# A change to a kernel

A Trainium2 kernel in Tile for eight cores. Each change is traced through the code before it is run; then its result is given, and at the end why.

## The inputs

From the reference program:

~~~python
D_MODEL = 1024
BATCH = 1
SEQ = 256
DEPTH = 2
MIX_WIDTH = D_MODEL
POOL_WIDTH = MIX_WIDTH // 2
POOL_WINDOWS = (2, 4, 8, 16)
N_POOL_GROUPS = len(POOL_WINDOWS)
POOL_GROUP = POOL_WIDTH // N_POOL_GROUPS
ATTN_WIDTH = MIX_WIDTH - POOL_WIDTH
HEAD_DIM = 64
N_HEADS = ATTN_WIDTH // HEAD_DIM
N_KV_HEADS = 2
GQA_GROUP = N_HEADS // N_KV_HEADS
WINDOW = 128
BLOCK = 128
Q_OFF = POOL_WIDTH
K_OFF = Q_OFF + N_HEADS * HEAD_DIM
V_OFF = K_OFF + N_KV_HEADS * HEAD_DIM
IN_WIDTH = V_OFF + N_KV_HEADS * HEAD_DIM
N_KEYS = 128
N_EXPERTS = N_KEYS * N_KEYS
PEER_HEADS = 8
PEER_TOPK = 16
D_KEY = 256
D_HALF = D_KEY // 2
PEER_CHUNK = 128
RMS_EPS = 1e-6
N_MOD = 6
kernel_name = "hybrid_pool_swa_peer_adaln_trunk"
_drawn_inputs = setup_float32
def setup_float32(seed: int = 0) -> dict:
    key = jax.random.key(0)
    ks = jax.random.split(key, 20)
    f32 = jnp.float32
    nrm = lambda k, shape, s: jax.random.normal(k, shape, f32) * s
    return {
        "x": nrm(ks[0], (BATCH, SEQ, D_MODEL), 1.0),
        "c": nrm(ks[1], (BATCH, D_MODEL), 1.0),
        "w_ada": nrm(ks[2], (DEPTH, D_MODEL, N_MOD * D_MODEL), 0.5 * D_MODEL ** -0.5),
        "b_ada": nrm(ks[3], (DEPTH, N_MOD * D_MODEL), 0.02),
        "norm1_g": 1.0 + nrm(ks[4], (DEPTH, D_MODEL), 0.05),
        "norm2_g": 1.0 + nrm(ks[5], (DEPTH, D_MODEL), 0.05),
        "w_in": nrm(ks[6], (DEPTH, D_MODEL, IN_WIDTH), D_MODEL ** -0.5),
        "pool_w": nrm(ks[7], (DEPTH, N_POOL_GROUPS, POOL_GROUP, POOL_GROUP), POOL_GROUP ** -0.5),
        "pool_scale": 1.0 + nrm(ks[8], (DEPTH, POOL_WIDTH), 0.1),
        "q_norm_g": 1.0 + nrm(ks[9], (DEPTH, HEAD_DIM), 0.05),
        "k_norm_g": 1.0 + nrm(ks[10], (DEPTH, HEAD_DIM), 0.05),
        "attn_sinks": nrm(ks[11], (DEPTH, N_HEADS), 0.5),
        "mix_norm_g": 1.0 + nrm(ks[12], (DEPTH, MIX_WIDTH), 0.05),
        "w_out": nrm(ks[13], (DEPTH, MIX_WIDTH, D_MODEL), MIX_WIDTH ** -0.5),
        "peer_wq": nrm(ks[14], (DEPTH, D_MODEL, PEER_HEADS * D_KEY), D_MODEL ** -0.5),
        "peer_subkeys": nrm(ks[15], (DEPTH, 2, N_KEYS, D_HALF), D_HALF ** -0.5),
        "peer_u": nrm(ks[16], (DEPTH, N_EXPERTS, D_MODEL), D_MODEL ** -0.5),
        "peer_v": nrm(ks[17], (DEPTH, N_EXPERTS, D_MODEL), PEER_HEADS ** -0.5),
    }
def setup_float32(seed=0):
    import zlib
    import numpy as np
    out = dict(_drawn_inputs(seed))
    spreads = {}
    factors = {'norm2_g': 3.08, 'q_norm_g': 5.081, 'k_norm_g': 5.027, 'attn_sinks': 8.0}
    for name, (base, spread) in spreads.items():
        noise = np.random.default_rng([zlib.crc32(name.encode()), seed]).standard_normal(out[name].shape)
        drawn = base * np.exp(spread * noise) if base else spread * noise
        out[name] = __import__('jax').numpy.asarray(drawn.astype(out[name].dtype))
    for name, factor in factors.items():
        out[name] = (out[name] * factor).astype(out[name].dtype)
    return out
def setup_inputs():
    return {k: jnp.asarray(v).astype(jnp.bfloat16) for k, v in setup_float32(0).items()}
~~~

## The kernel

This version passes the check below. Parts that the changes do not touch are left out, as marked.

~~~python
import numpy as np
from concourse import mybir
import concourse.bass as bass
AF = mybir.ActivationFunctionType
ALU = mybir.AluOpType
AX = mybir.AxisListType
BF = mybir.dt.bfloat16
F32 = mybir.dt.float32
F16 = mybir.dt.float16
U32 = mybir.dt.uint32
GROUP = [list(range(8))]
EPS = 1e-6
CORES = ("core_a", "core_b", "hbm")
WINDOWS = (2, 4, 8, 16)
NT = 16
def input_shard_spec():
    return {
        "w_ada": (None, None, CORES),
        "b_ada": (None, CORES),
        "peer_wq": (None, None, CORES),
        "peer_u": (None, CORES, None),
        "peer_v": (None, CORES, None),
    }
def bf16_np(a):
    import ml_dtypes
    return np.ascontiguousarray(a).astype(ml_dtypes.bfloat16)
def tables():
    p = np.arange(128)
    a = np.zeros((128, 258), np.float32)
    a[:, 0:128] = np.eye(128)
    a[:, 128:256] = 1.0
    a[:, 256:258] = p[:, None] // 64 == np.arange(2)[None, :]
    b = np.zeros((8, 128, 648), np.float32)
    b[:, :, 384:392] = p[:, None] // NT == np.arange(8)[None, :]
    inv = np.zeros((8, 4, 2, NT), np.float32)
    key = np.arange(256)
    for r in range(8):
        for hh in range(2):
            for q in range(128):
                h, t = q // NT, 128 * hh + NT * r + q % NT
                dist = t - key
                ok = (dist >= 0) & (dist < 128)
                row = np.where(ok, -(2.0 ** -(h + 1)) * dist, -1e30)
                if hh == 0:
                    b[r, q, 0:128] = row[0:128]
                else:
                    b[r, q, 128:384] = row
            for g, w in enumerate(WINDOWS):
                for t in range(NT):
                    inv[r, g, hh, t] = 1.0 / min(128 * hh + NT * r + t + 1, w)
    hi = bf16_np(inv).astype(np.float32)
    b[:, :, 392:520] = hi.reshape(8, 1, 128)
    b[:, :, 520:648] = (inv - hi).reshape(8, 1, 128)
    c = np.zeros((128, 1280 + 720), np.float32)
    c[:, 0:256] = np.repeat(np.arange(16), 16)
    c[:, 256:1280] = np.repeat(np.arange(128), 8)
    for v in range(3):
        for k in range(16):
            c[16 * v + k, 1280 + 240 * v + 112 + k] = 1.0
    return bf16_np(a), bf16_np(b.reshape(8 * 128, 648)), bf16_np(c)
def run(*gens):
    live = [g if isinstance(g, tuple) else (g, 1) for g in gens]
    while live:
        nxt = []
        for g, n in live:
            done = False
            for _ in range(n):
                try:
                    next(g)
                except StopIteration:
                    done = True
                    break
            if not done:
                nxt.append((g, n))
        live = nxt
def kernel(tc, ins, outs):
    nc = tc.nc
    out = outs[0]
    a_np, b_np, c_np = tables()
    a_d = nc.inline_tensor(a_np, name="a_tab")
    b_d = nc.inline_tensor(b_np, name="b_tab")
    c_d = nc.inline_tensor(c_np, name="c_tab")
    pid = nc.partition_id()
    with (
# ... lines 85 to 91 left out
    ):
        V_, S_, P_, T_ = nc.vector, nc.scalar, nc.gpsimd, nc.tensor
        rowsA = cp.tile([20, 128], BF, name="rowsA")
        rowsB = cp.tile([60, 128], BF, name="rowsB")
        ld = ld2 = nc.sync.dma_start
        epsc = cp.tile([128, 1], F32, name="epsc")
# ... lines 98 to 101 left out
        cst = cp.tile([128, 258], BF, name="cst")
        ld(cst[:], a_d[:])
        def load_rows():
            ld2(rowsB[0:16, :], ins["norm1_g"].rearrange("l (r f) -> (l r) f", f=128))
            ld2(rowsB[16:32, :], ins["norm2_g"].rearrange("l (r f) -> (l r) f", f=128))
            for l in range(2):
                ld2(rowsB[32 + 8 * l:36 + 8 * l, :], ins["mix_norm_g"][l, 0:512].rearrange("(r f) -> r f", f=128))
                ld2(
                    rowsB[36 + 8 * l:40 + 8 * l, :].rearrange("h (g d) -> h g d", g=2),
                    ins["mix_norm_g"][l, 512:1024].rearrange("(g h d) -> h g d", g=2, h=4),
                )
            ld2(rowsB[48:56, :], ins["pool_scale"].rearrange("l (r f) -> (l r) f", f=128))
            for k, nm in enumerate(("q_norm_g", "k_norm_g")):
                ld2(rowsB[56 + 2 * k:58 + 2 * k, :].rearrange("l (g d) -> l g d", g=2),
                    ins[nm][:, :].unsqueeze(1).broadcast_to([2, 2, 64]))
        xall = sp.tile([128, 2, 1024], BF, name="xall", tag="Gr0")
        xown = sp.tile([32, 1024], BF, name="xown", tag="s20")
        tab = cp.tile([128, 648], BF, name="tab")
        tabc = cp.tile([128, 2000], BF, name="tabc")
        sinks = cp.tile([1, 16], BF, name="sinks")
        wada, w_in, w_out, wq, vw, subk, pw, uT = {}, {}, {}, {}, {}, {}, {}, {}
        recent = []
        def big(dst, src):
            d = ld(dst, src)
            recent.append(d.ins.name)
            if len(recent) > 4:
                tc.add_manual_dep(d.ins, recent[-5], mybir.DependencyInfo(
                    mybir.DependencyClass.Sync, mybir.DependencyReason.DATA), reason="few loads in flight")
        def load_ada(l):
            wada[l] = wp.tile([128, 8, 768], BF, name="ada", tag=("vw", "ada1")[l])
            for i in range(2):
                (ld if l == 0 else big)(wada[l][:, 4 * i:4 * i + 4, :],
                    ins["w_ada"][l, 512 * i:512 * i + 512].rearrange("(c p) n -> p c n", p=128))
        def load_win(l):
            w_in[l] = wp.tile([128, 8, 1280], BF, name="w_in")
            for i in range(8):
                big(w_in[l][:, i, :], ins["w_in"][l, 128 * i:128 * i + 128])
        def load_wout(l):
            pw[l] = wp.tile([128, 4, 128], BF, name="pw")
            big(pw[l][:], ins["pool_w"][l].rearrange("g c d -> c g d"))
            w_out[l] = wp.tile([128, 8, 1024], BF, name="w_out")
            for i in range(4):
                big(w_out[l][:, i, :], ins["w_out"][l, 128 * i:128 * i + 128])
            for g in range(2):
                for i in range(2):
                    big(w_out[l][g * 64:(g + 1) * 64, 4 + 2 * i:6 + 2 * i, :],
                        ins["w_out"][l, 512 + g * 256 + 128 * i:640 + g * 256 + 128 * i].rearrange("(h d) n -> d h n", d=64))
        def load_wq(l):
            subk[l] = wp.tile([128, 2, 128], BF, name="subk")
            big(subk[l][:], ins["peer_subkeys"][l].rearrange("p n d -> n p d"))
            wq[l] = wp.tile([128, 8, 256], BF, name="wq")
            big(wq[l][:], ins["peer_wq"][l].rearrange("(c p) n -> p c n", p=128))
        def load_v(l):
            vw[l] = wp.tile([128, 16, 1024], BF, name="vw", tag="vw")
            for i in range(16):
                big(vw[l][:, i, :], ins["peer_v"][l, 128 * i:128 * i + 128])
        def load_u(l):
            uT[l] = [wp.tile([128, 1024], BF, name=f"uT{j}") for j in range(16)]
            for j in range(16):
                big(uT[l][j][:], ins["peer_u"][l, 128 * j:128 * j + 128])
        def U(l):
            for j in range(16):
                pt = psT.tile([128, 1024], BF, name="pt")
                for c in range(8):
                    T_.transpose(pt[:, 128 * c:128 * c + 128], uT[l][j][:, 128 * c:128 * c + 128], ident)
                if j % 3 == 2:
                    V_.tensor_copy(uT[l][j][:], pt[:])
                else:
                    S_.copy(uT[l][j][:], pt[:])
                yield
# ... lines 172 to 174 left out
        bias = tab[:, 0:384]
        hm = tab[:, 384:392]
        iotaI = tabc[:, 0:256].rearrange("p (i k) -> p i k", k=16)
# ... lines 178 to 183 left out
        load_win(0)
        ld2(tab[:], b_d[bass.ds(pid * 128, 128), :])
        ld2(sinks[:], ins["attn_sinks"].rearrange("l h -> (l h)")[None, :])
        load_wout(0)
        load_wq(0)
        big(tabc[:], c_d[:])
        load_u(0)
        load_ada(1)
        id16t = cp.tile([128, 128], F16, name="id16")
        V_.tensor_copy(id16t[:], ident)
        id16 = id16t[:]
        sm = cp.tile([128, 20], F32, name="sm")
        pt = psT.tile([128, 1024], BF, name="pt")
        T_.transpose(pt[:, 0:20], rowsA[:, :], ident[0:20, 0:20])
        V_.tensor_copy(sm[:], pt[:, 0:20])
        cond = cp.tile([128, 8], F16, name="cond")
        ce = cp.tile([128, 8], F32, name="ce")
# ... lines 201 to 205 left out
        smB = cp.tile([128, 60], F32, name="smB")
        qkg = cp.tile([128, 2], F32, name="qkg")
        def small_rows():
            pt = psT.tile([128, 1024], BF, name="pt")
            T_.transpose(pt[:, 0:60], rowsB[:, :], ident[0:60, 0:60])
            V_.tensor_copy(smB[:], pt[:, 0:60])
            V_.scalar_tensor_tensor(qkg[:], smB[:, 56:58], 0.125, smB[:, 58:60], op0=ALU.mult, op1=ALU.mult)
# ... lines 213 to 216 left out
        def rsqrt(dst, src, scale, key):
            n = 1
            for s_ in dst.shape[1:]:
                n *= s_
            tmp = sp.tile([128, n], F32, name=f"rs{n}_{key}")
            S_.activation(tmp[:], src, AF.Ln, bias=epsc[:], scale=scale)
            S_.activation(dst, tmp[:], AF.Exp, scale=-0.5)
        def exchange(dst, dst_ap, src_ap, stream, **kw):
            with tc.collective(replica_groups=GROUP, shared_outs=[dst], sems=1, stream=stream) as cc:
                (recv,) = cc.sems
                n = cc.remote_dma_broadcast_einops(dst_ap, src_ap, remote_sem=recv, **kw)
                cc.wait_inc(recv, n, acquire=[dst])
        GATHER = dict(repeat="R p f -> S p R f")
        A2A = dict(rearrange="R p S f -> S p R f")
        mod = {}
        def do_mod(l):
            pm = psG.tile([128, 512], F32, name="pg")
            for m in range(6):
                for k in range(8):
                    T_.matmul(pm[:, m:m + 1], wada[l][:, k, m * 128:(m + 1) * 128], cond[:, k:k + 1],
                              start=(k == 0), stop=(k == 7))
            if l == 0:
                small_rows()
            mown = cp.tile([128, 6], F32, name=f"mown{l}")
            V_.tensor_add(mown[:], pm[:, 0:6], sm[:, 8 + 6 * l:14 + 6 * l])
            md = cp.tile([128, 8, 6], F32, name=f"mod{l}")
            exchange(md[:], md[:], mown[:], "mod", **GATHER)
            mf = md[:].rearrange("p r f -> p (r f)")
            A1 = cp.tile([128, 8], F32, name=f"A1_{l}")
            A2 = cp.tile([128, 8], F32, name=f"A2_{l}")
            V_.scalar_tensor_tensor(A1[:], mf[:, 8:16], 1.0, n1g(l), op0=ALU.add, op1=ALU.mult)
            V_.scalar_tensor_tensor(A2[:], mf[:, 32:40], 1.0, n2g(l), op0=ALU.add, op1=ALU.mult)
            mod[l] = dict(B1=mf[:, 0:8], A1=A1[:], g1=mf[:, 16:24], B2=mf[:, 24:32], A2=A2[:], g2=mf[:, 40:48])
            yield
        def bc(ap, n):
            return ap.unsqueeze(2).broadcast_to([128, ap.shape[1], n])
        H = [dict(), dict()]
        qz = cp.tile([128, 2, 2, 4, NT], F16, name="qz")
        sqz = cp.tile([128, 2, 2, 4, NT], BF, name="sqz")
        P_.memset(qz[:], 0.0)
        P_.memset(sqz[:], 0.0)
        def new_hz(hh):
            hz = sp.tile([128, 9, 8, NT], F16, name=f"hz{hh}", tag=f"hx{hh}")
            H[hh]["hz"] = hz
            return hz
        def tables_for(name):
            S_.preload_act_table_set(name)
        E = mybir.EngineType
        ssq = cp.tile([128, 2], F32, name="ssq")
        rx = cp.tile([128, 2], F32, name="rx")
        xn = sp.tile([128, 2, 1024], F16, name="xn", tag="ge0")
# ... lines 268 to 273 left out
        pt = psT.tile([128, 1024], BF, name="pt")
        for c in range(8):
            T_.transpose(pt[:, 32 * c:32 * c + 32], xown[:, 128 * c:128 * c + 128], ident[0:32, 0:32])
        x0 = sp.tile([128, 8, 2, NT], F32, name="x0")
        V_.tensor_copy(x0[:].rearrange("p c h t -> p (c h t)"), pt[:, 0:256])
        inv = cp.tile([128, 4, 2, NT], F32, name="inv")
        sinkr = cp.tile([128, 2], F32, name="sinkr")
        scs = {}
        for hh in range(2):
            scs[hh] = cp.tile([128, 257], F32, name=f"sc{hh}")
        def sinks_prep():
            P_.tensor_add(inv[:].rearrange("p g a t -> p (g a t)"), tab[:, 392:520], tab[:, 520:648])
            pg = psG.tile([128, 512], F32, name="pg")
            T_.matmul(pg[:, 0:16], ones[0:1, :], sinks[:], start=True, stop=True)
            sinkp = cp.tile([128, 2, 8], F32, name="sinkp")
            V_.tensor_mul(sinkp[:], pg[:, 0:16].rearrange("p (a h) -> p a h", h=8),
                          hm.unsqueeze(1).broadcast_to([128, 2, 8]))
            V_.reduce_sum(sinkr[:], sinkp[:], axis=AX.X)
        def h_first(hh):
            hz = new_hz(hh)
            pt = psT.tile([128, 1024], F16, name="pt")
            for c in range(8):
                T_.transpose(pt[:, 128 * c:128 * c + 128], xn[:, hh, c * 128:(c + 1) * 128], id16)
            for c in range(8):
                src = pt[:, 128 * c:128 * c + 128].rearrange("p (r t) -> p r t", t=NT)
                if hh == 0:
                    V_.tensor_scalar(hz[:, 1:9, c, :], src, mod[0]["A1"][:, c:c + 1], mod[0]["B1"][:, c:c + 1],
                                     op0=ALU.mult, op1=ALU.add)
                else:
                    S_.activation(hz[:, 1:9, c, :], src, AF.Identity, bias=mod[0]["B1"][:, c:c + 1],
                                  scale=mod[0]["A1"][:, c:c + 1])
            yield
        def norm_mod(xt, A, B, hs_out, key, bank):
            n = xt.shape[2]
            tk = 0 if key == "b" else key
            sq = sp.tile([128, 8, n], BF, name=f"sq{key}", tag=f"sq{tk}")
            S_.activation(sq[:], xt, AF.Square)
            xa = sp.tile([128, 8, n], F32, name=f"xa{key}", tag=f"xa{tk}")
# ... lines 312 to 316 left out
            r = sp.tile([128, n], F32, name=f"rstd{key}", tag=f"rstd{tk}")
# ... lines 318 to 323 left out
        KT, VT = {}, {}
        def M(l, hs):
            nh, a, W = len(hs), hs[0], w_in[l]
            N = NT * nh
# ... lines 328 to 330 left out
            def bank():
                turn[0] += 1
                if nh == 2 and turn[0] % 2:
                    return psA.tile([128, 512], F32, name="pa")
                return psG.tile([128, 512], F32, name="pg")
            hw = sp.tile([128, 8, nh, 2, NT], F16, name=f"hw{key}", tag=f"hw{tk}")
            for i, hh in enumerate(hs):
                hz = H[hh]["hz"]
                if hh == 0:
                    P_.memset(hz[:, 0], 0.0)
                    edge = sp.tile([128, 8, NT], F16, name="edge")
# ... lines 342 to 351 left out
            sqk = sp.tile([128, 128 * nh], BF, name=f"sqk{key}", tag=f"sqk{tk}")
# ... lines 353 to 371 left out
            rr = sp.tile([128, 3 * nh], F32, name=f"rr{key}", tag=f"rr{tk}")
            rsqrt(rr[:], b2[:, 0:3 * nh], 1.0 / 64, key)
            kraw = sp.tile([128, 128 * nh], F16, name=f"kraw{key}", tag=f"kraw{tk}")
# ... lines 375 to 380 left out
            pT = sp.tile([128, 4, nh, 32], F32, name=f"pT{key}", tag="pT")
            S_.copy(pT[:].rearrange("p g i t -> p (g i t)"), b3[:, 256:256 + 8 * N])
            a2 = sp.tile([128, 4, nh, 32], F32, name=f"a2{key}", tag="a2")
            a4 = sp.tile([128, 4, nh, 32], F32, name=f"a4{key}", tag="a4")
# ... lines 385 to 390 left out
            pooled = sp.tile([128, 4, nh, NT], F16, name=f"pooled{key}", tag=f"pooled{tk}")
            P_.tensor_sub(pooled[:], a4[:, :, :, 16:32], pT[:, :, :, 16:32])
            yield
            rkb = sp.tile([128, 2 * nh, 64], F16, name=f"rkb{key}", tag=f"rkb{tk}")
# ... lines 395 to 398 left out
            kt_ = sp.tile([128, 128 * nh], F16, name=f"KT{key}", tag=f"KT{tk}")
            V_.tensor_mul(kt_[:], kraw[:], b2[:, 128:128 + 128 * nh])
            for i, hh in enumerate(hs):
                for c in range(8):
                    T_.matmul(b3[:, 128 * i:128 * i + 128], W[:, c, 1152:1280], H[hh]["hz"][:, 1:9, c, :],
                              start=(c == 0), stop=(c == 7))
            vT = sp.tile([128, 128 * nh], F16, name=f"vT{key}", tag=f"vT{tk}")
            S_.copy(vT[:], b3[:, 0:128 * nh])
            for i, hh in enumerate(hs):
# ... lines 408 to 411 left out
            for hh in hs:
                for kh in range(hh + 1):
                    T_.matmul(b4[:, off[hh] + 128 * kh:off[hh] + 128 * kh + 128], qz[:, hh].rearrange("p g h t -> p (g h t)"),
                              KT[kh], start=True, stop=True)
            nmx, den, prs = {}, {}, {}
            for hh in hs:
# ... lines 418 to 421 left out
                nmx[hh] = sp.tile([128, 1], F32, name=f"nmx{hh}")
                V_.tensor_reduce(nmx[hh][:], sc[:, 0:nk + 1], axis=AX.X, op=ALU.max, negate=True)
                prs[hh] = sp.tile([128, 257], F16, name=f"pr{hh}")
                den[hh] = sp.tile([128, 1], F32, name=f"den{hh}")
                S_.activation(prs[hh][:, 0:nk + 1], sc[:, 0:nk + 1], AF.Exp, bias=nmx[hh][:], accum_out=den[hh][:])
                yield
            pt = psT.tile([128, 1024], F16, name="pt")
            for i in range(nh):
                T_.transpose(pt[:, 128 * i:128 * i + 128], vT[:, 128 * i:128 * i + 128], id16)
            vt_ = sp.tile([128, 128 * nh], F16, name=f"VT{key}", tag=f"VT{tk}")
# ... lines 432 to 435 left out
            pt = psT.tile([128, 1024], F16, name="pt")
            prT = sp.tile([128, 128 * (2 * nh - 1 + (a if nh == 1 else 0))], F16, name=f"prT{key}", tag=f"prT{tk}")
# ... lines 438 to 448 left out
            y = sp.tile([128, 8, nh, NT], F32, name=f"y{key}", tag=f"y{tk}")
# ... lines 450 to 463 left out
            ysq = sp.tile([128, 8, N], BF, name=f"ysq{key}", tag=f"ysq{tk}")
# ... lines 465 to 470 left out
            ry = sp.tile([128, 2 * N], F32, name=f"ry{key}", tag=f"ry{tk}")
            rsqrt(ry[:], b5[:, 384:384 + 2 * N], 1.0 / 512, key)
            yn = sp.tile([128, 8, N], F16, name=f"yn{key}", tag=f"yn{tk}")
# ... lines 474 to 481 left out
            x1 = sp.tile([128, 8, nh, NT], F32, name=f"x1{key}")
# ... lines 483 to 489 left out
            h2 = {hh: sp.tile([128, 8, NT], F16, name=f"h2{hh}") for hh in hs}
            yield from norm_mod(x1f, mod[l]["A2"], mod[l]["B2"], [h2[hh][:] for hh in hs], key, bank)
            for hh in hs:
                h2a = sp.tile([128, 8, 8, NT], F16, name=f"h2a{hh}", tag=f"hx{hh}")
                exchange(h2a[:], h2a[:].rearrange("p r c t -> p r (c t)"), h2[hh][:].rearrange("p c t -> p (c t)"), f"q{hh}", **GATHER)
                H[hh]["h2a"] = h2a
        def subkeys(l):
            pt = psT.tile([128, 1024], BF, name="pt")
            for p in range(2):
                T_.transpose(pt[:, 128 * p:128 * p + 128], subk[l][:, p, :], ident)
            subT = sp.tile([128, 256], BF, name="subT")
            S_.copy(subT[:], pt[:, 0:256])
            subk[l] = subT
            yield
        def Q(l, hh):
            s = H[hh]
            pq = psT.tile([128, 512], F32, name="pq", tag="pt")
            for p in range(2):
                for c in range(8):
                    T_.matmul(pq[:, 128 * p:128 * p + 128], wq[l][:, c, 128 * p:128 * p + 128], s["h2a"][:, :, c, :],
                              start=(c == 0), stop=(c == 7))
            qb = sp.tile([128, 2, 128], F16, name=f"qb{hh}")
            S_.copy(qb[:].rearrange("p q t -> p (q t)"), pq[:, 0:256])
            yield
            pS = psT.tile([128, 512], F32, name="pS", tag="pt")
            for p in range(2):
                T_.matmul(pS[:, 128 * p:128 * p + 128], qb[:, p], subk[l][:, 128 * p:128 * p + 128], start=True, stop=True)
            sS = sp.tile([128, 256], F32, name=f"sS{hh}")
            S_.copy(sS[:], pS[:, 0:256])
            s["sS"] = sS
            yield
        def Ra(l, hh):
            s = H[hh]
            sS = s["sS"]
            tv = sp.tile([128, 2, 16], F32, name=f"tv{hh}")
            ti = sp.tile([128, 2, 16], U32, name=f"ti{hh}")
            s2 = sp.tile([128, 256], F32, name=f"s2{hh}", tag=f"s2{hh}")
            for p in range(2):
                src, rep = sS[:, 128 * p:128 * p + 128], s2[:, 128 * p:128 * p + 128]
                V_.max(tv[:, p, 0:8], src)
                V_.max_index(ti[:, p, 0:8], tv[:, p, 0:8], src)
                yield
                V_.match_replace(rep, tv[:, p, 0:8], src, -1e30)
                V_.max(tv[:, p, 8:16], rep)
                yield
                V_.max_index(ti[:, p, 8:16], tv[:, p, 8:16], rep)
            tif = sp.tile([128, 2, 16], F16, name=f"tif{hh}")
            S_.copy(tif[:], ti[:])
            cand = sp.tile([128, 256], F32, name=f"cand{hh}", tag=f"cand{hh}")
            V_.tensor_add(cand[:].rearrange("p (i j) -> p i j", i=16),
                          tv[:, 0, :].unsqueeze(2).broadcast_to([128, 16, 16]),
                          tv[:, 1, :].unsqueeze(1).broadcast_to([128, 16, 16]))
            yield
            bv = sp.tile([128, 16], F32, name=f"bv{hh}")
            bj = sp.tile([128, 16], U32, name=f"bj{hh}")
            c2 = sp.tile([128, 256], F32, name=f"c2{hh}", tag=f"s2{hh}")
            V_.max(bv[:, 0:8], cand[:])
            V_.match_replace(c2[:], bv[:, 0:8], cand[:], -1e30)
            yield
            V_.max(bv[:, 8:16], c2[:])
            nb = sp.tile([128, 1], F32, name=f"nb{hh}")
            gs = sp.tile([128, 1], F32, name=f"gs{hh}")
            V_.tensor_scalar_mul(nb[:], bv[:, 0:1], -1.0 if (l, hh) == (1, 0) else -0.5)
            pk = sp.tile([128, 3, 16], F16, name=f"pk{hh}")
            th = sp.tile([128, 2, 16], F32, name=f"th{hh}")
            if (l, hh) == (1, 0):
                S_.activation(th[:, 0, :], bv[:], AF.Exp, bias=nb[:])
            else:
                S_.activation(th[:, 0, :], bv[:], AF.Tanh, bias=nb[:], scale=0.5)
            yield
            V_.max_index(bj[:, 0:8], bv[:, 0:8], cand[:])
            V_.max_index(bj[:, 8:16], bv[:, 8:16], c2[:])
            yield
            ku = sp.tile([128, 2, 16], U32, name=f"ku{hh}")
            V_.tensor_single_scalar(ku[:, 0, :], bj[:], 4, op=ALU.logical_shift_right)
            V_.tensor_single_scalar(ku[:, 1, :], bj[:], 15, op=ALU.bitwise_and)
            kf = sp.tile([128, 2, 16], F16, name=f"kf{hh}")
            V_.tensor_copy(kf[:], ku[:])
            yield
            L = sp.tile([128, 2, 16, 16], F16, name=f"L{hh}", tag=f"cand{hh}")
            for p in range(2):
                V_.tensor_tensor(L[:, p], kf[:, p, :].unsqueeze(1).broadcast_to([128, 16, 16]), iotaI, op=ALU.is_equal)
                V_.tensor_mul(L[:, p], L[:, p], tif[:, p, :].unsqueeze(2).broadcast_to([128, 16, 16]))
                yield
            with nc.allow_low_precision("indices below 128 are exact"):
                V_.reduce_sum(pk[:, 0:2, :], L[:].rearrange("p q i k -> p q k i"), axis=AX.X)
            if (l, hh) != (1, 0):
                V_.tensor_scalar(th[:, 1, :], th[:, 0, :], -1.0, 1.0, op0=ALU.mult, op1=ALU.add)
                V_.reciprocal(th[:, 1, :], th[:, 1, :])
                V_.scalar_tensor_tensor(th[:, 0, :], th[:, 0, :], 1.0, th[:, 1, :], op0=ALU.add, op1=ALU.mult)
            V_.reduce_sum(gs[:], th[:, 0, :], axis=AX.X)
            V_.reciprocal(gs[:], gs[:])
            V_.tensor_scalar_mul(pk[:, 2, :], th[:, 0, :], gs[:])
            yield
            pt = psT.tile([128, 1024], F16, name="pt")
            T_.transpose(pt[0:48, 0:128], pk[:].rearrange("p a k -> p (a k)"), id16)
            pkS = sp.tile([48, 128], F16, name=f"pkS{hh}")
            V_.tensor_copy(pkS[:], pt[0:48, 0:128])
            pkR = sp.tile([48, 8, NT], F16, name=f"pkR{hh}")
            exchange(pkR[:], pkR[:], pkS[:].rearrange("p (s t) -> p s t", t=NT), f"k{hh}", **A2A)
            s["pkR"] = pkR
            yield
        def Rb(l, hh):
            s = H[hh]
            pkR = s["pkR"]
            pX = psT.tile([128, 512], F32, name="pX", tag="pt")
            for v in range(3):
                for h in range(8):
                    o = 1280 + 240 * v + 112 - 16 * h
                    T_.matmul(pX[:, NT * v:NT * v + NT], tabc[0:48, o:o + 128], pkR[:, h, :], start=(h == 0), stop=(h == 7))
            pkT = sp.tile([128, 3, NT], F16, name=f"pkT{hh}")
            V_.tensor_copy(pkT[:].rearrange("p a t -> p (a t)"), pX[:, 0:3 * NT])
            yield
            Gs = sp.tile([128, 128, NT], F16, name=f"Gs{hh}", tag=f"Gs{hh}")
            for b in range(2):
                oh1 = sp.tile([128, 128, 8], F16, name="oh1", bufs=2)
                oh2 = sp.tile([128, 128, 8], F16, name="oh2", bufs=2)
                tb = lambda a: pkT[:, a, 8 * b:8 * b + 8].unsqueeze(1).broadcast_to([128, 128, 8])
                V_.tensor_tensor(oh1[:], iotaB, tb(0), op=ALU.is_equal)
                yield
                V_.tensor_tensor(oh2[:], iotaB, tb(1), op=ALU.is_equal)
                yield
                P_.tensor_mul(oh1[:], oh1[:], tb(2))
                for bb in range(2):
                    pG = psO.tile([128, 512], F32, name="po")
                    for q in range(4):
                        t = 4 * bb + q
                        T_.matmul(pG[:, 128 * q:128 * q + 128], oh2[:, :, t], oh1[:, :, t], start=True, stop=True)
                    t0 = 8 * b + 4 * bb
                    S_.copy(Gs[:, :, t0:t0 + 4], pG[:].rearrange("p (q n) -> p n q", q=4))
                yield
            Gr = sp.tile([128, 8, 16, NT], F16, name=f"Gr{hh}")
            exchange(Gr[:], Gr[:].rearrange("p r i t -> p r (i t)"), Gs[:].rearrange("p (s i) t -> p s (i t)", i=16),
                     f"g{hh}", **A2A)
            s["Gr"] = Gr
            yield
        def A(l, hh):
            s = H[hh]
            ge = sp.tile([128, 16, 128], F16, name=f"ge{hh}", tag=f"ge{hh}")
            for jj in range(4):
                pa = psA.tile([128, 512], F32, name="pa")
                for q in range(4):
                    for c in range(8):
                        T_.matmul(pa[:, 128 * q:128 * q + 128], uT[l][4 * jj + q][:, 128 * c:128 * c + 128], s["h2a"][:, :, c, :],
                                  start=(c == 0), stop=(c == 7))
                    yield
                S_.activation(ge[:, 4 * jj:4 * jj + 4, :].rearrange("p j t -> p (j t)"), pa[:], AF.Gelu)
            s["ge"] = ge
            yield
        def O(l, hh):
            s = H[hh]
            ge = s["ge"]
            for i in range(4):
                gv = ge[:, 4 * i:4 * i + 4, :].rearrange("p j (r t) -> p j r t", t=NT)
                V_.tensor_mul(gv, gv, s["Gr"][:, :, 4 * i:4 * i + 4, :].rearrange("p r j t -> p j r t"))
            oS = sp.tile([128, 8, 8, NT], F16, name=f"oS{hh}", tag=f"Gs{hh}")
            for cq in range(2):
                po = psO.tile([128, 512], F32, name="po")
                for q in range(4):
                    c = 4 * cq + q
                    for j in range(16):
                        T_.matmul(po[:, 128 * q:128 * q + 128], vw[l][:, j, 128 * c:128 * c + 128], ge[:, j, :],
                                  start=(j == 0), stop=(j == 15))
                    if q < 3:
                        yield
                dst = oS[:, :, 4 * cq:4 * cq + 4, :].rearrange("p s c t -> p c s t")
                src = po[:].rearrange("p (c s t) -> p c s t", c=4, t=NT)
                if cq == 0:
                    S_.copy(dst, src)
                else:
                    V_.tensor_copy(dst, src)
                yield
            oR = sp.tile([128, 8, 8, NT], F16, name=f"oR{hh}", tag=f"hx{hh}")
            exchange(oR[:], oR[:].rearrange("p r c t -> p r (c t)"), oS[:].rearrange("p s c t -> p s (c t)"), f"o{hh}", **A2A)
            s["oR"] = oR
            yield
        def N(l, hh):
            s = H[hh]
            oR = s["oR"]
            pf = psO.tile([128, 512], F32, name="po")
            for r in range(8):
                T_.matmul(pf[:, 0:128], id16, oR[:, r].rearrange("p c t -> p (c t)"), start=(r == 0), stop=(r == 7))
            x2 = sp.tile([128, 8, NT], F32, name=f"x2{hh}")
            V_.tensor_mul(x2[:], pf[:, 0:128].rearrange("p (c t) -> p c t", c=8), bc(mod[l]["g2"], NT))
            V_.tensor_add(x2[:], x2[:], s["x1"])
            s["x"] = x2[:]
            yield
            if l == 0:
                hn = sp.tile([128, 8, NT], F16, name=f"hn{hh}")
                yield from norm_mod(x2[:], mod[1]["A1"], mod[1]["B1"], [hn[:]], hh, lambda: psA.tile([128, 512], F32, name="pa"))
                hz = new_hz(hh)
                exchange(hz[:, 1:9], hz[:, 1:9].rearrange("p r c t -> p r (c t)"), hn[:].rearrange("p c t -> p (c t)"),
                         f"h{hh}", **GATHER)
            else:
                xb = sp.tile([128, 8, NT], BF, name=f"xb{hh}")
                V_.tensor_copy(xb[:], x2[:])
                pt = psT.tile([128, 1024], BF, name="pt")
                for c in range(8):
                    T_.transpose(pt[0:NT, 128 * c:128 * c + 128], xb[:, c, :], ident)
                xo = sp.tile([NT, 1024], BF, name="xo", tag=f"xo{hh}")
                V_.tensor_copy(xo[:], pt[0:NT, :])
                s["xo"] = xo
                fin = wp.tile([NT, 8, 1024], BF, name=f"fin{hh}", tag=("w_in", "w_out")[hh])
                exchange(fin[:], fin[:], xo[:], f"h{hh}", **GATHER)
                ld(out[0, 128 * hh:128 * hh + 128].rearrange("(r p) d -> p r d", p=NT), fin[:])
            yield
        LNEXP, GELU = "natural_log_exp_and_others", "gelu_and_others"
        with tc.manual_schedule(engines={E.PE, E.Activation, E.DVE}):
            run(do_mod(0))
            run(h_first(0))
            run(h_first(1))
            sinks_prep()
            run(M(0, (0, 1)), late(U(0), 7))
            tables_for(GELU)
            run(subkeys(0))
            run(Q(0, 0))
            run(Q(0, 1))
# ... lines 707 to 710 left out
            run((Ra(0, 0), 2), late(Ra(0, 1), 3), (chain(A(0, 0), do_mod(1), A(0, 1)), 3))
            load_u(1)
            u1 = U(1)
            run(Rb(0, 0), late(Rb(0, 1), 2), first(u1, 8))
            tables_for(LNEXP)
            run(O(0, 0))
            run(O(0, 1), late(N(0, 0), 5), u1)
            load_v(1)
            run(subkeys(1))
            run(M(1, (0,)), late(N(0, 1), 5))
            run(Q(1, 0))
            run(M(1, (1,)), Ra(1, 0))
            tables_for(GELU)
            run((chain(A(1, 0), A(1, 1)), 2), late(chain(Q(1, 1), Ra(1, 1)), 2), late(Rb(1, 0), 1))
            run(Rb(1, 1))
            tables_for(LNEXP)
            run(O(1, 0))
            run(O(1, 1), late(N(1, 0), 5))
            run(N(1, 1))
def first(gen, n):
    for _ in range(n):
        next(gen)
        yield
def late(gen, n):
    for _ in range(n):
        yield
    yield from gen
def chain(*gens):
    for g in gens:
        yield from g
~~~

## The check

Each version is built for the chip and then run in the instruction-level simulator with its race detector on. The run must end, and the outputs must be finite and agree with the reference within bounds. A version can fail by a data race, a semaphore race, a deadlock, NaN or inf, wrong values, a read of memory that it has not written, or a refusal by the build. The simulator fills memory that was never written with NaN and refuses most reads of bytes that still belong to an earlier tile. Tile gives a tile its slot at its first write; tiles of one tag take their slots in the order in which the code first writes them, while other ready work may be reordered; a deadlock over slots is found when the kernel is built. The race detector takes semaphore waits and drains, with what follows from them, as order. Queue order serves between TensorE's matmuls and transposes, except in the row-tile case below; on another engine it does not order a compute instruction's write after an earlier compute instruction's read, whatever the distance. It also counts as data races, when nothing orders them, two engines on one PSUM bank and 32-partition quadrant, reads included; two matmuls from different row tiles of one tiling mode into one bank and quadrant; and two Pool instructions in which different Q7 cores both read or both write the same 16 partitions, the cores being counted from each operand's start partition. A wait on an engine's compute instruction covers its earlier compute instructions. Most reads of SBUF or PSUM bytes last written under another tensor's name are refused, padding included.

## Change 1, to the kernel above

~~~diff
--- before.py
+++ after.py
@@ -24,6 +24,8 @@
 def bf16_np(a):
     import ml_dtypes
     return np.ascontiguousarray(a).astype(ml_dtypes.bfloat16)
+PAIRS = ([(0, j) for j in range(16)] + [(1, j) for j in range(8)] + [(i, j) for i in (2, 3) for j in range(5)]
+         + [(i, j) for i in range(4, 8) for j in range(3)] + [(i, 0) for i in range(8, 16)])
 def tables():
     p = np.arange(128)
     a = np.zeros((128, 258), np.float32)
@@ -52,34 +54,32 @@
     b[:, :, 392:520] = hi.reshape(8, 1, 128)
     b[:, :, 520:648] = (inv - hi).reshape(8, 1, 128)
     c = np.zeros((128, 1280 + 720), np.float32)
-    c[:, 0:256] = np.repeat(np.arange(16), 16)
+    c[:, 0:256] = 15 - np.repeat(np.arange(16), 16)
     c[:, 256:1280] = np.repeat(np.arange(128), 8)
     for v in range(3):
         for k in range(16):
             c[16 * v + k, 1280 + 240 * v + 112 + k] = 1.0
-    return bf16_np(a), bf16_np(b.reshape(8 * 128, 648)), bf16_np(c)
+    d = np.zeros((128, 312), np.uint32)
+    d[:, 0:256] = 127 - np.arange(256) % 128
+    d[:, 256:310] = [255 - (16 * i + j) for i, j in PAIRS]
+    return bf16_np(a), bf16_np(b.reshape(8 * 128, 648)), bf16_np(c), d
 def run(*gens):
-    live = [g if isinstance(g, tuple) else (g, 1) for g in gens]
+    live = [[g[1], n, g[0], g[2]] for n, g in enumerate(gens)]
     while live:
-        nxt = []
-        for g, n in live:
-            done = False
-            for _ in range(n):
-                try:
-                    next(g)
-                except StopIteration:
-                    done = True
-                    break
-            if not done:
-                nxt.append((g, n))
-        live = nxt
+        item = min(live, key=lambda x: x[:2])
+        try:
+            dt = next(item[2])
+            item[0] += item[3] if dt is None else dt
+        except StopIteration:
+            live.remove(item)
 def kernel(tc, ins, outs):
     nc = tc.nc
     out = outs[0]
-    a_np, b_np, c_np = tables()
+    a_np, b_np, c_np, d_np = tables()
     a_d = nc.inline_tensor(a_np, name="a_tab")
     b_d = nc.inline_tensor(b_np, name="b_tab")
     c_d = nc.inline_tensor(c_np, name="c_tab")
+    d_d = nc.inline_tensor(d_np, name="d_tab")
     pid = nc.partition_id()
     with (
         tc.sbuf_pool(name="const", bufs=1) as cp,
@@ -118,6 +118,7 @@
         xown = sp.tile([32, 1024], BF, name="xown", tag="s20")
         tab = cp.tile([128, 648], BF, name="tab")
         tabc = cp.tile([128, 2000], BF, name="tabc")
+        tabd = cp.tile([128, 312], U32, name="tabd")
         sinks = cp.tile([1, 16], BF, name="sinks")
         wada, w_in, w_out, wq, vw, subk, pw, uT = {}, {}, {}, {}, {}, {}, {}, {}
         recent = []
@@ -181,12 +182,13 @@
         for k in range(2):
             ld(xown[NT * k:NT * k + NT, :], ins["x"][0, bass.ds(pid * NT + 128 * k, NT), :])
         load_rows()
+        ld(tab[:], b_d[bass.ds(pid * 128, 128), :])
+        ld(sinks[:], ins["attn_sinks"].rearrange("l h -> (l h)")[None, :])
         load_win(0)
-        ld2(tab[:], b_d[bass.ds(pid * 128, 128), :])
-        ld2(sinks[:], ins["attn_sinks"].rearrange("l h -> (l h)")[None, :])
         load_wout(0)
         load_wq(0)
         big(tabc[:], c_d[:])
+        big(tabd[:], d_d[:])
         load_u(0)
         load_ada(1)
         id16t = cp.tile([128, 128], F16, name="id16")
@@ -241,6 +243,7 @@
             V_.tensor_add(mown[:], pm[:, 0:6], sm[:, 8 + 6 * l:14 + 6 * l])
             md = cp.tile([128, 8, 6], F32, name=f"mod{l}")
             exchange(md[:], md[:], mown[:], "mod", **GATHER)
+            yield
             mf = md[:].rearrange("p r f -> p (r f)")
             A1 = cp.tile([128, 8], F32, name=f"A1_{l}")
             A2 = cp.tile([128, 8], F32, name=f"A2_{l}")
@@ -289,6 +292,7 @@
             V_.tensor_mul(sinkp[:], pg[:, 0:16].rearrange("p (a h) -> p a h", h=8),
                           hm.unsqueeze(1).broadcast_to([128, 2, 8]))
             V_.reduce_sum(sinkr[:], sinkp[:], axis=AX.X)
+            yield
         def h_first(hh):
             hz = new_hz(hh)
             pt = psT.tile([128, 1024], F16, name="pt")
@@ -399,12 +403,6 @@
             kt_ = sp.tile([128, 128 * nh], F16, name=f"KT{key}", tag=f"KT{tk}")
             V_.tensor_mul(kt_[:], kraw[:], b2[:, 128:128 + 128 * nh])
             for i, hh in enumerate(hs):
-                for c in range(8):
-                    T_.matmul(b3[:, 128 * i:128 * i + 128], W[:, c, 1152:1280], H[hh]["hz"][:, 1:9, c, :],
-                              start=(c == 0), stop=(c == 7))
-            vT = sp.tile([128, 128 * nh], F16, name=f"vT{key}", tag=f"vT{tk}")
-            S_.copy(vT[:], b3[:, 0:128 * nh])
-            for i, hh in enumerate(hs):
                 KT[hh] = kt_[:, 128 * i:128 * i + 128]
             yield
             b4 = bank()
@@ -413,6 +411,12 @@
                 for kh in range(hh + 1):
                     T_.matmul(b4[:, off[hh] + 128 * kh:off[hh] + 128 * kh + 128], qz[:, hh].rearrange("p g h t -> p (g h t)"),
                               KT[kh], start=True, stop=True)
+            for i, hh in enumerate(hs):
+                for c in range(8):
+                    T_.matmul(b3[:, 128 * i:128 * i + 128], W[:, c, 1152:1280], H[hh]["hz"][:, 1:9, c, :],
+                              start=(c == 0), stop=(c == 7))
+            vT = sp.tile([128, 128 * nh], F16, name=f"vT{key}", tag=f"vT{tk}")
+            S_.copy(vT[:], b3[:, 0:128 * nh])
             nmx, den, prs = {}, {}, {}
             for hh in hs:
                 nk, sc = 128 * (hh + 1), scs[hh]
@@ -514,81 +518,98 @@
             pS = psT.tile([128, 512], F32, name="pS", tag="pt")
             for p in range(2):
                 T_.matmul(pS[:, 128 * p:128 * p + 128], qb[:, p], subk[l][:, 128 * p:128 * p + 128], start=True, stop=True)
-            sS = sp.tile([128, 256], F32, name=f"sS{hh}")
-            S_.copy(sS[:], pS[:, 0:256])
-            s["sS"] = sS
+            s["pS"] = pS
             yield
         def Ra(l, hh):
             s = H[hh]
-            sS = s["sS"]
+            OP, STEP = ALU, 0.33
+            sE = sp.tile([128, 2, 128], F32, name=f"sE{hh}")
+            flat = lambda t: t.rearrange("p q n -> p (q n)").bitcast(U32)
+            V_.scalar_tensor_tensor(flat(sE[:]), s["pS"][:, 0:256].bitcast(U32), 0xFFFFFF80, tabd[:, 0:256],
+                                    op0=OP.bitwise_and, op1=OP.bitwise_or)
+            yield 0.5
             tv = sp.tile([128, 2, 16], F32, name=f"tv{hh}")
+            s2 = sp.tile([128, 2, 128], F32, name=f"s2{hh}", tag=f"s2{hh}")
+            for p in range(2):
+                V_.max(tv[:, p, 0:8], sE[:, p])
+            yield 0.4
+            for p in range(2):
+                V_.match_replace(s2[:, p], tv[:, p, 0:8], sE[:, p], -1e30)
+            yield 0.4
+            for p in range(2):
+                V_.max(tv[:, p, 8:16], s2[:, p])
+            yield 0.5
+            cand = sp.tile([128, 54], F32, name=f"cand{hh}")
+            u, w = tv[:, 0], tv[:, 1]
+            V_.tensor_scalar_add(cand[:, 0:16], w, u[:, 0:1])
+            V_.tensor_scalar_add(cand[:, 16:24], w[:, 0:8], u[:, 1:2])
+            V_.tensor_tensor(cand[:, 24:34].rearrange("p (i j) -> p i j", i=2), u[:, 2:4].unsqueeze(2).broadcast_to([128, 2, 5]),
+                             w[:, 0:5].unsqueeze(1).broadcast_to([128, 2, 5]), op=OP.add)
+            V_.tensor_tensor(cand[:, 34:46].rearrange("p (i j) -> p i j", i=4), u[:, 4:8].unsqueeze(2).broadcast_to([128, 4, 3]),
+                             w[:, 0:3].unsqueeze(1).broadcast_to([128, 4, 3]), op=OP.add)
+            V_.tensor_scalar_add(cand[:, 46:54], u[:, 8:16], w[:, 0:1])
             ti = sp.tile([128, 2, 16], U32, name=f"ti{hh}")
-            s2 = sp.tile([128, 256], F32, name=f"s2{hh}", tag=f"s2{hh}")
-            for p in range(2):
-                src, rep = sS[:, 128 * p:128 * p + 128], s2[:, 128 * p:128 * p + 128]
-                V_.max(tv[:, p, 0:8], src)
-                V_.max_index(ti[:, p, 0:8], tv[:, p, 0:8], src)
-                yield
-                V_.match_replace(rep, tv[:, p, 0:8], src, -1e30)
-                V_.max(tv[:, p, 8:16], rep)
-                yield
-                V_.max_index(ti[:, p, 8:16], tv[:, p, 8:16], rep)
+            V_.tensor_single_scalar(flat(ti[:]), flat(tv[:]), 127, op=OP.bitwise_and)
+            yield 0.5
+            cE = sp.tile([128, 54], F32, name=f"cE{hh}")
+            V_.scalar_tensor_tensor(cE[:].bitcast(U32), cand[:].bitcast(U32), 0xFFFFFF00, tabd[:, 256:310],
+                                    op0=OP.bitwise_and, op1=OP.bitwise_or)
             tif = sp.tile([128, 2, 16], F16, name=f"tif{hh}")
-            S_.copy(tif[:], ti[:])
-            cand = sp.tile([128, 256], F32, name=f"cand{hh}", tag=f"cand{hh}")
-            V_.tensor_add(cand[:].rearrange("p (i j) -> p i j", i=16),
-                          tv[:, 0, :].unsqueeze(2).broadcast_to([128, 16, 16]),
-                          tv[:, 1, :].unsqueeze(1).broadcast_to([128, 16, 16]))
-            yield
+            S_.activation(tif[:], ti[:], AF.Copy, bias=127.0, scale=-1.0)
+            yield 0.25
             bv = sp.tile([128, 16], F32, name=f"bv{hh}")
-            bj = sp.tile([128, 16], U32, name=f"bj{hh}")
-            c2 = sp.tile([128, 256], F32, name=f"c2{hh}", tag=f"s2{hh}")
-            V_.max(bv[:, 0:8], cand[:])
-            V_.match_replace(c2[:], bv[:, 0:8], cand[:], -1e30)
-            yield
+            c2 = sp.tile([128, 54], F32, name=f"c2{hh}")
+            V_.max(bv[:, 0:8], cE[:])
+            yield 0.25
+            V_.match_replace(c2[:], bv[:, 0:8], cE[:], -1e30)
+            yield 0.25
             V_.max(bv[:, 8:16], c2[:])
+            yield 0.25
+            ku = sp.tile([128, 2, 16], U32, name=f"ku{hh}")
+            V_.tensor_scalar(ku[:, 0, :], bv[:].bitcast(U32), 255, 4, op0=OP.bitwise_and, op1=OP.logical_shift_right)
+            V_.tensor_single_scalar(ku[:, 1, :], bv[:].bitcast(U32), 15, op=OP.bitwise_and)
             nb = sp.tile([128, 1], F32, name=f"nb{hh}")
-            gs = sp.tile([128, 1], F32, name=f"gs{hh}")
             V_.tensor_scalar_mul(nb[:], bv[:, 0:1], -1.0 if (l, hh) == (1, 0) else -0.5)
-            pk = sp.tile([128, 3, 16], F16, name=f"pk{hh}")
+            yield 0.2
+            kf = sp.tile([128, 2, 16], F16, name=f"kf{hh}")
+            V_.tensor_copy(kf[:], ku[:])
             th = sp.tile([128, 2, 16], F32, name=f"th{hh}")
             if (l, hh) == (1, 0):
                 S_.activation(th[:, 0, :], bv[:], AF.Exp, bias=nb[:])
             else:
                 S_.activation(th[:, 0, :], bv[:], AF.Tanh, bias=nb[:], scale=0.5)
-            yield
-            V_.max_index(bj[:, 0:8], bv[:, 0:8], cand[:])
-            V_.max_index(bj[:, 8:16], bv[:, 8:16], c2[:])
-            yield
-            ku = sp.tile([128, 2, 16], U32, name=f"ku{hh}")
-            V_.tensor_single_scalar(ku[:, 0, :], bj[:], 4, op=ALU.logical_shift_right)
-            V_.tensor_single_scalar(ku[:, 1, :], bj[:], 15, op=ALU.bitwise_and)
-            kf = sp.tile([128, 2, 16], F16, name=f"kf{hh}")
-            V_.tensor_copy(kf[:], ku[:])
-            yield
-            L = sp.tile([128, 2, 16, 16], F16, name=f"L{hh}", tag=f"cand{hh}")
+            yield 0.25
+            L = sp.tile([128, 2, 16, 16], F16, name=f"L{hh}")
+            pk = sp.tile([128, 3, 16], F16, name=f"pk{hh}")
+            gs = sp.tile([128, 1], F32, name=f"gs{hh}")
             for p in range(2):
-                V_.tensor_tensor(L[:, p], kf[:, p, :].unsqueeze(1).broadcast_to([128, 16, 16]), iotaI, op=ALU.is_equal)
-                V_.tensor_mul(L[:, p], L[:, p], tif[:, p, :].unsqueeze(2).broadcast_to([128, 16, 16]))
-                yield
+                V_.tensor_tensor(L[:, p], kf[:, p, :].unsqueeze(1).broadcast_to([128, 16, 16]), iotaI, op=OP.is_equal)
+            if (l, hh) != (1, 0):
+                V_.tensor_scalar(th[:, 1, :], th[:, 0, :], -1.0, 1.0, op0=OP.mult, op1=OP.add)
+            yield 0.4
+            V_.tensor_mul(L[:, 0], L[:, 0], tif[:, 0, :].unsqueeze(2).broadcast_to([128, 16, 16]))
+            if (l, hh) != (1, 0):
+                V_.reciprocal(th[:, 1, :], th[:, 1, :])
+            V_.tensor_mul(L[:, 1], L[:, 1], tif[:, 1, :].unsqueeze(2).broadcast_to([128, 16, 16]))
+            if (l, hh) != (1, 0):
+                V_.scalar_tensor_tensor(th[:, 0, :], th[:, 0, :], 1.0, th[:, 1, :], op0=OP.add, op1=OP.mult)
+            yield 0.9
             with nc.allow_low_precision("indices below 128 are exact"):
-                V_.reduce_sum(pk[:, 0:2, :], L[:].rearrange("p q i k -> p q k i"), axis=AX.X)
-            if (l, hh) != (1, 0):
-                V_.tensor_scalar(th[:, 1, :], th[:, 0, :], -1.0, 1.0, op0=ALU.mult, op1=ALU.add)
-                V_.reciprocal(th[:, 1, :], th[:, 1, :])
-                V_.scalar_tensor_tensor(th[:, 0, :], th[:, 0, :], 1.0, th[:, 1, :], op0=ALU.add, op1=ALU.mult)
-            V_.reduce_sum(gs[:], th[:, 0, :], axis=AX.X)
+                V_.reduce_sum(pk[:, 0, :], L[:, 0].rearrange("p i k -> p k i"), axis=AX.X)
+                V_.reduce_sum(gs[:], th[:, 0, :], axis=AX.X)
+                V_.reduce_sum(pk[:, 1, :], L[:, 1].rearrange("p i k -> p k i"), axis=AX.X)
             V_.reciprocal(gs[:], gs[:])
+            yield 0.8
             V_.tensor_scalar_mul(pk[:, 2, :], th[:, 0, :], gs[:])
-            yield
             pt = psT.tile([128, 1024], F16, name="pt")
             T_.transpose(pt[0:48, 0:128], pk[:].rearrange("p a k -> p (a k)"), id16)
+            yield 0.4
             pkS = sp.tile([48, 128], F16, name=f"pkS{hh}")
             V_.tensor_copy(pkS[:], pt[0:48, 0:128])
             pkR = sp.tile([48, 8, NT], F16, name=f"pkR{hh}")
             exchange(pkR[:], pkR[:], pkS[:].rearrange("p (s t) -> p s t", t=NT), f"k{hh}", **A2A)
             s["pkR"] = pkR
-            yield
+            yield 3.5
         def Rb(l, hh):
             s = H[hh]
             pkR = s["pkR"]
@@ -599,25 +620,26 @@
                     T_.matmul(pX[:, NT * v:NT * v + NT], tabc[0:48, o:o + 128], pkR[:, h, :], start=(h == 0), stop=(h == 7))
             pkT = sp.tile([128, 3, NT], F16, name=f"pkT{hh}")
             V_.tensor_copy(pkT[:].rearrange("p a t -> p (a t)"), pX[:, 0:3 * NT])
-            yield
+            yield 0.4
             Gs = sp.tile([128, 128, NT], F16, name=f"Gs{hh}", tag=f"Gs{hh}")
             for b in range(2):
                 oh1 = sp.tile([128, 128, 8], F16, name="oh1", bufs=2)
                 oh2 = sp.tile([128, 128, 8], F16, name="oh2", bufs=2)
                 tb = lambda a: pkT[:, a, 8 * b:8 * b + 8].unsqueeze(1).broadcast_to([128, 128, 8])
                 V_.tensor_tensor(oh1[:], iotaB, tb(0), op=ALU.is_equal)
-                yield
+                yield 0.6
                 V_.tensor_tensor(oh2[:], iotaB, tb(1), op=ALU.is_equal)
-                yield
-                P_.tensor_mul(oh1[:], oh1[:], tb(2))
+                yield 0.6
+                V_.tensor_mul(oh1[:], oh1[:], tb(2))
+                yield 0.7
                 for bb in range(2):
                     pG = psO.tile([128, 512], F32, name="po")
                     for q in range(4):
                         t = 4 * bb + q
                         T_.matmul(pG[:, 128 * q:128 * q + 128], oh2[:, :, t], oh1[:, :, t], start=True, stop=True)
                     t0 = 8 * b + 4 * bb
-                    S_.copy(Gs[:, :, t0:t0 + 4], pG[:].rearrange("p (q n) -> p n q", q=4))
-                yield
+                    (S_.copy if bb == 0 else V_.tensor_copy)(Gs[:, :, t0:t0 + 4], pG[:].rearrange("p (q n) -> p n q", q=4))
+                yield 0.1
             Gr = sp.tile([128, 8, 16, NT], F16, name=f"Gr{hh}")
             exchange(Gr[:], Gr[:].rearrange("p r i t -> p r (i t)"), Gs[:].rearrange("p (s i) t -> p s (i t)", i=16),
                      f"g{hh}", **A2A)
@@ -695,46 +717,38 @@
             yield
         LNEXP, GELU = "natural_log_exp_and_others", "gelu_and_others"
         with tc.manual_schedule(engines={E.PE, E.Activation, E.DVE}):
-            run(do_mod(0))
-            run(h_first(0))
-            run(h_first(1))
-            sinks_prep()
-            run(M(0, (0, 1)), late(U(0), 7))
+            run((do_mod(0), 0, 1))
+            run((h_first(0), 0, 1))
+            run((h_first(1), 0, 1))
+            run((M(0, (0, 1)), 0, 1.0), (sinks_prep(), 2.5, 1), (U(0), 11, 0.9))
             tables_for(GELU)
-            run(subkeys(0))
-            run(Q(0, 0))
-            run(Q(0, 1))
+            mod1 = do_mod(1)
+            run((subkeys(0), 0, 1), (Q(0, 0), 0, 1), (Q(0, 1), 0.5, 1))
             load_v(0)
             load_win(1)
             load_wout(1)
             load_wq(1)
-            run((Ra(0, 0), 2), late(Ra(0, 1), 3), (chain(A(0, 0), do_mod(1), A(0, 1)), 3))
+            run((Ra(0, 0), 0, 1), (Ra(0, 1), 1, 1), (chain(A(0, 0), first(mod1, 1), A(0, 1), mod1), 0, 0.53),
+                (Rb(0, 0), 10, 1), (Rb(0, 1), 11.5, 1))
             load_u(1)
             u1 = U(1)
-            run(Rb(0, 0), late(Rb(0, 1), 2), first(u1, 8))
             tables_for(LNEXP)
-            run(O(0, 0))
-            run(O(0, 1), late(N(0, 0), 5), u1)
+            run((O(0, 0), 0, 1.06))
+            run((O(0, 1), 0, 1.06), (N(0, 0), 4.5, 0.8))
             load_v(1)
-            run(subkeys(1))
-            run(M(1, (0,)), late(N(0, 1), 5))
-            run(Q(1, 0))
-            run(M(1, (1,)), Ra(1, 0))
+            run((subkeys(1), 0, 1))
+            run((M(1, (0,)), 0, 1), (N(0, 1), 3.5, 0.8), (u1, 3, 0.9))
+            run((Q(1, 0), 0, 1))
+            run((M(1, (1,)), 0, 1), (Ra(1, 0), 0, 1))
             tables_for(GELU)
-            run((chain(A(1, 0), A(1, 1)), 2), late(chain(Q(1, 1), Ra(1, 1)), 2), late(Rb(1, 0), 1))
-            run(Rb(1, 1))
+            run((chain(A(1, 0), A(1, 1)), 0, 0.53), (chain(Q(1, 1), Ra(1, 1)), 3.2, 1), (Rb(1, 0), 0.5, 1), (Rb(1, 1), 15, 1))
             tables_for(LNEXP)
-            run(O(1, 0))
-            run(O(1, 1), late(N(1, 0), 5))
-            run(N(1, 1))
+            run((O(1, 0), 0, 1.06))
+            run((O(1, 1), 0, 1.06), (N(1, 0), 4.5, 0.8))
+            run((N(1, 1), 0, 1))
 def first(gen, n):
     for _ in range(n):
-        next(gen)
-        yield
-def late(gen, n):
-    for _ in range(n):
-        yield
-    yield from gen
+        yield next(gen)
 def chain(*gens):
     for g in gens:
         yield from g
~~~

### Trace

1. The diff in order:
   - `PAIRS`, 54 index pairs.
   - `tables`: `c[:, 0:256]` reversed, new `d` [128, 312] uint32.
   - `run`: a clock scheduler over `(gen, start, step)`.
   - `tabd`, 1248 bytes per partition, loaded by `big`; the `tab` and `sinks` loads move ahead of `load_win(0)`.
   - `do_mod`: a yield after its exchange. `sinks_prep`: now a generator.
   - `M`: V matmuls into `b3` move behind the score matmuls into `b4`.
   - `Q`: keeps `pS` in PSUM; `sS` goes.
   - `Ra`: packs indices into low mantissa bits; new tiles `sE`, `cE`, separate `c2` and `L`.
   - `Rb`: `oh1` product on Vector, half of the `Gs` copies on Vector.
   - Main schedule: `Rb` beside `A`, `u1` beside `M(1, (0,))`; `late` removed.

2. Table arithmetic. `PAIRS` counts 16 + 8 + 2·5 + 4·3 + 8 = 54, filling columns 256:310. A pair in the top 16 of sorted sums needs (i+1)(j+1) ≤ 16: i=0 needs 16, i=1 8, i=2 5, i=3 4, i=4 3, i=5..7 2, i=8..15 1. Every such pair is listed. The candidate slices 0:16, 16:24, 24:34, 34:46, 46:54 follow the same order, so the label of column 24 is (2,0), of 34 (4,0), of 53 (15,0). Labels and columns agree.

3. Index decoding. Column n of a half gets 127 − n in its low 7 bits; `ti` masks 127, and the activation gives 127 − (127 − n) = n. For pair (3,2) the code is 255 − 50 = 205; 205 >> 4 = 12 and 205 & 15 = 13. `iotaI` row i holds 15 − i, so 12 meets row 3 and 13 meets row 2. `tif[:, p, i]` is then picked. `late` has no remaining caller. The index path is right.

4. Precision. Does clearing bits spoil the values? Seven bits of 23 are replaced in scores and eight in sums, so relative error stays near 2^-15, below that of the F16 weights. Labels make values in a row distinct, so `match_replace` with -1e30 removes eight definite entries. Only near-ties can change choice. The exponent is untouched by either mask, so no NaN arises from finite scores.

5. Operand legality. `V_.scalar_tensor_tensor(flat(sE[:]), s["pS"][:, 0:256].bitcast(U32), 0xFFFFFF80, tabd[:, 0:256], ...)` takes one PSUM and one SBUF tensor; the limit of one PSUM tensor input is kept. Both ops are bitwise; the Trainium skill's page on DVE scalar operands says that in this mode streams pass raw and an immediate is a raw 32-bit pattern, so the mask is not rounded. `AF.Copy` has float bias and scale, and takes U32 input as the removed `S_.copy(tif[:], ti[:])` did. `gs` is F32; both F16 sums stay inside `allow_low_precision`.

6. `pS` lifetime. Could a kept bank starve `psT`? In layer 0 the clock gives `pt` (subkeys, 0), `pq` (0), `pq` (0.5), `pS` (1), `pS` (1.5). Even with two slots, each allocation follows the reader of the tile two back: the `subT` copy, then each `qb` copy. The next users are `Ra` at 0 and 1, reading both `pS` before any further `psT` tile; `A` uses `psA`, `do_mod` `psG`. In layer 1 `Ra(1, 0)` reads at time 0, right after M's first step. `Q(1, 1)` writes `pS` at 4.2 and `Ra` reads at 5.2; `Rb(1, 0)` took its only `pX` at 0.5. No slot waits on a later reader there.

7. `Ra`'s `pt` is now held across a yield of 0.4. `Ra(0, 0)` transposes at 5.85 and copies at 6.25; `Ra(0, 1)` at 6.85 and 7.25; `pX` comes at 10. In `run((M(1, (1,)), 0, 1), (Ra(1, 0), 0, 1))` M's step at 6 falls in between and may take `pt` tiles. M's two `pt` tiles are consumed by copies of M, and one held slot leaves another if the pool has at least two; slots come from a free pool. Pool sizes and part of M are not printed, so this stays a small residue.

8. `pkR` order. `Rb(0, 0)` at 10 needs the exchange of 6.25, `Rb(0, 1)` at 11.5 that of 7.25. `Ra(1, 1)` starts at 5.2, exchanges at 11.45, and `Rb(1, 1)` starts at 15. `Rb(1, 0)` follows a complete `Ra(1, 0)`. No stale layer-0 `pkR` is picked up.

9. `oh1`/`oh2`, two slots shared by both halves. First writes of `oh1`: 10.4, 11.9, 12.4, 13.9; matmul reads: 12.3 for the first, 13.8 for the second. The third write follows the first read, the fourth the second. `oh2`: 11.0, 12.5, 13.0, 14.5, with the same readers. At most two are live. The Pool product's removal takes the cross-engine waits with it; its replacement reads and rewrites `oh1`, dependencies Tile tracks within Vector too.

10. `Gs` copies: `bb == 0` writes t0..t0+3 on ScalarE, `bb == 1` the next four on Vector, from different `po` tiles. Bytes are disjoint and the banks differ, so neither SBUF nor PSUM conflicts.

11. `b3` and `b4` together. With nh = 1 all come from `psG`; `b2` and `b3` already coexisted, `kt_` being the last printed reader of `b2`. `b4` can take that slot; the scores need `KT` anyway. `b3[:, 0:128*nh]` is written later than before. For nh = 2, `turn` alternates pools. `vT` still precedes its transposes. Nothing circular shows.

12. `sinks_prep` at 2.5 against M at 0, 1, 2, 3. `inv` and `sinkr` must be written before M's readers in code order. Both readers fall in unprinted lines: `inv` presumably beside `pooled`, `sinkr` beside `scs`. Yields before `pooled` are partly unprinted, so no printed line shows a fault here.

13. `do_mod(1)` in two parts: `first(mod1, 1)` issues the exchange, the later `mod1` sets `mod[1]`, before `N(0, 0)` uses it. `u1` begins after `load_u(1)`, finishes in its own run, and `A(1, 0)` comes later. The unprinted lines of `norm_mod` are untouched. `psO`: O's second `po` is taken at 4.24 and `pf` at 4.5, the same overlap as with `late(N(0, 0), 5)` before.

14. Space: per half about +0.6 KiB (`cand`, `c2`, `cE` of 216 bytes, less `bj`), plus 1.25 KiB for `tabd`; the total cannot be formed, and the growth is small.

15. Weighing: no fault follows from printed lines. The riskiest new access is Vector's raw-bit read of `pS` in PSUM, closed by `Ra`'s first instruction preceding every later `psT` tile. Residues are the place of `sinks_prep` among M's hidden yields, and `psT` slots in step 7. The forecast is a pass.

Verdict before the run: it passes the check (chance of passing: 73 in 100).

### Result

The version read memory that it had not written, or went out of bounds.

~~~text
concourse.bass_interp.WorkerFailure: Worker process crashed during simulation: 1 (exit code 1), 2 (exit code 1), 3 (exit code 1), 4 (exit code 1), 5 (exit code 1), 6 (exit code 1), 7 (exit code 1), 8 (exit code 1)
Worker 1 raised RuntimeError: Attempt to read data for sbuf tensor inv_255 (id: 52) accessed memory that's uninitialized
(The other workers' errors are in this exception's `raised`, and on stderr.)
~~~

## Trying a fix

The message, whose excerpt shows only worker 1's error in full, says that an access to `inv_255` met uninitialized SBUF. The only printed writer of `inv` is the `P_.tensor_add` in `sinks_prep`. Before the change, the plain call ran in full ahead of M. Now the body runs only when the generator is first stepped: `(sinks_prep(), 2.5, 1)` starts after M's steps at 0, 1 and 2. The reader of `inv` is in left-out lines, likely the pooling code before `pooled`, and so likely in one of those steps. A read traced before its write gets no dependency on it. Step 12 left this order open. The write must be traced before its reader in M; starting `sinks_prep` first at time 0 ensures that without knowing M's hidden yields, and covers `sinkr` too.

~~~diff
--- before.py
+++ after.py
@@ -721,5 +721,5 @@
             run((h_first(0), 0, 1))
             run((h_first(1), 0, 1))
-            run((M(0, (0, 1)), 0, 1.0), (sinks_prep(), 2.5, 1), (U(0), 11, 0.9))
+            run((sinks_prep(), 0, 1), (M(0, (0, 1)), 0, 1.0), (U(0), 11, 0.9))
             tables_for(GELU)
             mod1 = do_mod(1)
~~~

At time 0 the lower list position wins, so the whole body of `sinks_prep` is traced before M's first instruction, as in the passing kernel; `inv` and `sinkr` are then written before every reader. M stays ahead of U in a tie, and no tile or space is added. The `psG` tile returns to its old place. What remains is a second fault hidden by the crash, such as `psT` slots in layer 1 or wrong values in the new `Ra`; a pass is likelier. Chance of passing: 80 in 100.

The patched version passed the check.

The run confirms that tracing `sinks_prep` before M's first step removes the read of unwritten memory; the patched version was not run on a chip. The reader's place among the left-out lines was a guess, which the patch does not need. The patch cures the fault but gives up the interleaving with M. Another place is the `inv` add alone, moved ahead of M, with the `sinkr` work left at 2.5; no run tested that.

## Why change 1 failed

Tile orders a read only after writes already traced. The scheduler resumes the smallest clock, so a reader in M's segments at 0, 1 or 2 waits for nothing, and the add becomes a later write. The reader's line is not printed; that it lies in one of these segments follows from the message and from the patch, which changes only the tracing order. Before the change the whole call stood ahead of M, so the order did not depend on M's yields. It needs no luck in timing once restored, since Tile then makes the read wait for the add.

A chip would be harmed: the read would take whatever the bytes held, and what is computed from `inv`, likely the pooled values, would be wrong (not run).

The trace in hindsight. Step 12 reached the place and left it. It set the right test, then put the reader "presumably beside `pooled`" and stopped. Printed code went further. `inv` has the shape `[128, 4, 2, NT]` of pooling reciprocals, and the line after the pooled subtraction is `yield`. The third of the segments that now precede the writer ends at M's third yield. The pooling block comes early in M, ahead of `KT`, the scores and the softmax, so an order that had been certain rested on a yield count. Step 15 ranked this as a residue beneath the PSUM read of `pS`, which the patched version keeps and which passed.

Step 14 holds: `L` needs the 1024 bytes that the shared `cand` tag had, `sE` those of `sS`, so with slots padded to a multiple of 32 bytes `cand`, `c2` and `cE` less `bj` add 3 · 224 − 64 = 608 bytes per half, the stated 0.6 KiB.

To carry over. When a setup call that ran to completion before a routine becomes a generator interleaved with it, place each of its writes and the reads that need it on the scheduler's clock, and see that the write is traced first: Tile orders a read only after writes already traced.
